# A change to a kernel

A Trainium2 kernel in raw Bass. Each change is traced through the code before it is run; then its result is given, and at the end why.

## The inputs

From the reference program:

~~~python
D_MODEL = 1024
BATCH = 1
SEQ = 512
DEPTH = 2
N_A_LAYERS = DEPTH // 2
N_B_LAYERS = DEPTH - N_A_LAYERS
EPS = 1e-6
CHUNK = 128
A_WIDTH = 2 * D_MODEL
A_GROUP_WIDTH = 256
A_GROUPS = A_WIDTH // A_GROUP_WIDTH
HEAD_DIM = 128
DILATED_GROUPS = ((128, 1), (512, 4), (2048, 16))
N_GROUPS = len(DILATED_GROUPS)
Q_HEADS_PER_GROUP = D_MODEL // HEAD_DIM
KV_HEADS_PER_GROUP = 2
Q_PER_KV = Q_HEADS_PER_GROUP // KV_HEADS_PER_GROUP
N_Q_HEADS = N_GROUPS * Q_HEADS_PER_GROUP
N_KV_HEADS = N_GROUPS * KV_HEADS_PER_GROUP
B_WIDTH = Q_HEADS_PER_GROUP * HEAD_DIM
BAND = 128
DEPTH_2 = 1
HEAD_DIM_2 = 64
FOX_HEADS = 8
DIFF_HEADS = 4
FOX_WIDTH = FOX_HEADS * HEAD_DIM_2
DIFF_WIDTH = DIFF_HEADS * 2 * HEAD_DIM_2
MIX_WIDTH = FOX_WIDTH + DIFF_WIDTH
IN_WIDTH = 3 * FOX_WIDTH + FOX_HEADS + 3 * DIFF_WIDTH
D_FF = ((8 * D_MODEL // 3 + 255) // 256) * 256
BLOCK_Q = 128
_drawn_inputs = setup_inputs
def setup_inputs(seed=0):
    out = dict(first_inputs(seed))
    for name, value in second_inputs(seed + 1).items():
        if name != "x":
            out[name + "_2"] = value
    return out
def setup_inputs(seed=0):
    import zlib
    import numpy as np
    out = dict(_drawn_inputs(seed))
    spreads = {}
    factors = {'a_ada_b': 8.0,
     'a_norm_g': 4.894,
     'a_sgu_g': 8.0,
     'a_b_spatial': 8.0,
     'kv_ada_b': 8.0,
     'kv_norm_g': 8.0,
     'k_norm_g': 8.0,
     'b_ada_b': 8.0,
     'b_norm_g': 8.0,
     'b_q_norm_g': 8.0,
     'ln1_g_2': 42.424,
     'ln2_g_2': 42.761,
     'b_f_2': 192.487,
     'fox_qk_g_2': 59.235,
     'diff_qk_g_2': 64.0,
     'diff_lam_2': 3.196,
     'diff_norm_g_2': 200.0}
    for name, (base, spread) in spreads.items():
        noise = np.random.default_rng([zlib.crc32(name.encode()), seed]).standard_normal(out[name].shape)
        drawn = base * np.exp(spread * noise) if base else spread * noise
        out[name] = __import__('jax').numpy.asarray(drawn.astype(out[name].dtype))
    for name, factor in factors.items():
        out[name] = (out[name] * factor).astype(out[name].dtype)
    return out
~~~

## The kernel

This version passes the check below. Parts that the changes do not touch are left out, as marked.

~~~python
import math
import numpy as np
import concourse.bass as bass
from concourse import mybir
from concourse.alu_op_type import AluOpType as ALU
F32 = mybir.dt.float32
F32R = mybir.dt.float32r
ACT = mybir.ActivationFunctionType
AX = mybir.AxisListType.X
P = 128
TOK = 512
TB = TOK // P
DM = 1024
KT = DM // P
EPS = 1e-6
AW = 2 * DM
AT = AW // P
GROUPS = 8
# ... lines 19 to 56 left out
def constants():
    i, j = np.arange(P)[:, None], np.arange(P)[None, :]
    ident = np.eye(P)
    ones = np.ones((P, P))
    half = np.kron(np.eye(2), np.ones((64, 64)))
# ... lines 62 to 71 left out
    slopes = np.broadcast_to(-np.array(SLOPES_B, np.float32), (P, 24))
    last = np.broadcast_to(np.array([EPS, 0.0, 0.0, 0.0]), (P, 4))
    tiles = [ident, ones, half, causal_t, np.where(d >= 0, d, FAR), np.where(i >= j, 0.0, -FAR), slopes, last]
    return [np.concatenate(part, axis=1).astype(np.float32) for part in (tiles, blocks)]
K_ID, K_ONE, K_HALF, K_TRI, K_DIST, K_MASK = 0, P, 2 * P, 3 * P, 4 * P, 4 * P + TOK
# ... lines 77 to 79 left out
def program(nc, d):
    base = 16512
    top = [base]
    def at(name, shape, off, dt=F32):
        return nc.alloc_sbuf_tensor_at(name, shape, dt, offset=off)
# ... lines 85 to 88 left out
    KB = 1024
# ... lines 90 to 108 left out
    v_sums = at("v_sums", [P, TB, GROUPS], take(128))
# ... lines 110 to 118 left out
    ident, ones, half_ones = consts[:, K_ID:K_ID + P], consts[:, K_ONE:K_ONE + P], consts[:, K_HALF:K_HALF + P]
# ... lines 120 to 132 left out
    big = top[0]
    v = at("v", [P, TB, AW], big)
    y_lo = at("y_lo", [P, TB, AW], big, F32R)
    y_hi = at("y_hi", [P, AT, TOK], big + 32 * KB, F32R)
    ada_up = [at(f"ada_up{s}", [P, 2, DM], big + 8 * KB * s) for s in range(UP)]
    ada_v = [at(f"ada_v{s}", [P, DM], big + 32 * KB + 4 * KB * s) for s in range(4)]
    x_n = at("x_n", [P, KT, TOK], big + 48 * KB)
    h_full = at("h_full", [P, KT, TOK], big + 48 * KB)
    csil = [at("csil0", [P, DM], big + 68 * KB), at("csil1", [P, DM], T[0])]
    ws_t = at("ws_t", [P, GROUPS, P], big + 64 * KB)
    ada_out = [at(f"ada_out{s}", [P, DM], off) for s, off in enumerate((off_ada, off_ada + 4 * KB, big + 64 * KB, big + 68 * KB))]
    b_sp = at("b_sp", [P, GROUPS, P], off_blocks)
    gelu_u = [at(f"gelu_u{s}", [P, TOK], T[2 + s]) for s in range(2)]
    tanh_z = at("tanh_z", [P, TOK], T[4])
    mixed = [at(f"mixed{s}", [P, TOK], T[5 + s]) for s in range(2)]
    v_stage = [at(f"v_stage{s}", [P, TB, P], T[7 + s]) for s in range(2)]
    v_sq = at("v_sq", [P, TB, 256], T[2])
    k_t = at("k_t", [P, NKV, TOK], big)
    v_b = at("v_b", [P, TB, NKV * P], big + 12 * KB)
    hk_hi = at("hk_hi", [P, KT, TOK], big + 24 * KB, F32R)
    hk_lo = at("hk_lo", [P, KT, TOK], big + 40 * KB, F32R)
    yb_hi = at("yb_hi", [P, QH, TOK], big + 24 * KB, F32R)
    yb_lo = at("yb_lo", [P, QH, TOK], big + 40 * KB, F32R)
    q_n = [[at(f"q_n{s}_{n}", [P, TOK], (big + 68 * KB, off_rstd, T[1])[n] if s == 0 else big + (56 + 2 * n) * KB) for n in range(3)]
           for s in range(2)]
    s_b = at("s_b", [P, 768], big + 62 * KB)
    p_t = at("p_t", [P, 768], big + 65 * KB)
    z_b = [at("z_b0", [P, TOK], T[2]), at("z_b1", [P, TOK], T[5])]
    z_t = at("z_t", [P, TOK], T[7])
    yb = at("yb", [P, TOK], T[8])
    blocks = at("blocks", [P, 9, P], off_blocks)
    qk = [[at(f"qk{s}_{n}", [P, TOK], big + (4 * s + n) * 2 * KB) for n in range(4)] for s in range(2)]
# ... lines 165 to 173 stand in the diff
    wf_lo = at("wf_lo", [P, KT, P], big + 60 * KB, F32R)
    gate_abs = at("gate_abs", [8, TOK], T[5])
    gate_exp = at("gate_exp", [8, TOK], T[5])
# ... lines 177 to 183 stand in the diff
    gu_hi = at("gu_hi", [P, FF1, TOK], big, F32R)
    gu_lo = at("gu_lo", [P, FF1, TOK], big + 32 * KB, F32R)
    tanh_g = [at(f"tanh_g{s}", [P, TOK], T[2 + s]) for s in range(2)]
    gu = [at(f"gu{s}", [P, TOK], T[4 + s]) for s in range(2)]
    G = [nc.alloc_psum_tensor(f"acc{n}", [P, TOK], F32) for n in range(4)]
    T0 = nc.alloc_psum_tensor("turn0", [P, TOK], F32)
    T1 = nc.alloc_psum_tensor("turn1", [P, TOK], F32)
    NB = nc.alloc_psum_tensor("norm", [P, TOK], F32)
    AD = nc.alloc_psum_tensor("ada", [P, TOK], F32)
    FIRST_V = ((G[0], T0, G[1], T1), (G[2], AD, G[3], NB))
    def sem(name):
        return nc.alloc_semaphore(name)
    vecs_loaded, consts_loaded, ws_loaded = sem("vecs_loaded"), sem("consts_loaded"), sem("ws_loaded")
    x_loaded = [sem("x_loaded0"), sem("x_loaded1")]
    small_loaded, blocks_loaded, stored = sem("small_loaded"), sem("blocks_loaded"), sem("stored")
    w_loaded = [sem("w_loaded0"), sem("w_loaded1")]
    c_loaded, c_spread_in, csil_ready = sem("c_loaded"), sem("c_spread_in"), sem("csil_ready")
    ada_loaded, ada_up_loaded = [sem("ada_loaded0"), sem("ada_loaded1")], [sem(f"ada_up_loaded{s}") for s in range(UP)]
    ada_v_loaded, ada_out_loaded = [sem(f"ada_v_loaded{s}") for s in range(4)], [sem(f"ada_out_loaded{s}") for s in range(4)]
    c2_loaded = sem("c2_loaded")
    w_first_loaded = [sem("w_first_loaded0"), sem("w_first_loaded1")]
    ada_done, mods_ready = sem("ada_done"), sem("mods_ready")
    up_done, up_out, gsa_done = sem("up_done"), sem("up_out"), sem("gsa_done")
    xn_done, one_ready = sem("xn_done"), sem("one_ready")
    hi_done, lo_done = sem("hi_done"), sem("lo_done")
    mm_done, acc_freed, v_gelu_done = sem("mm_done"), sem("acc_freed"), sem("v_gelu_done")
    gains_ready, ws_ready = sem("gains_ready"), sem("ws_ready")
    lam_part, lam_exp, lam_ready = sem("lam_part"), sem("lam_exp"), sem("lam_ready")
    sq_ready, sq_added, qsq_ready = sem("sq_ready"), sem("sq_added"), sem("qsq_ready")
    sum_done, ln_done, y0_done, half_done = sem("sum_done"), sem("ln_done"), sem("y0_done"), sem("half_done")
    newton_done, rstd_done = sem("newton_done"), sem("rstd_done")
    gs_done, hx_done, hhi_done, hlo_done = sem("gs_done"), sem("hx_done"), sem("hhi_done"), sem("hlo_done")
    hx_start = sem("hx_start")
    v_sums_done, v_stat_dve, v_stat_act = sem("v_sums_done"), sem("v_stat_dve"), sem("v_stat_act")
    v_staged, mix_done, mix_freed = sem("v_staged"), sem("mix_done"), sem("mix_freed")
    gelu_done, tanh_done, uz_done = sem("gelu_done"), sem("tanh_done"), sem("uz_done")
    y_done, yhi_done, ylo_done = sem("y_done"), sem("yhi_done"), sem("ylo_done")
    qk_done, s_freed, max_done, exp_done = sem("qk_done"), sem("s_freed"), sem("max_done"), sem("exp_done")
    inv_done, p_ready, turn_done = sem("inv_done"), sem("p_ready"), sem("turn_done")
    pt_act, pt_dve, pv_done = sem("pt_act"), sem("pt_dve"), sem("pv_done")
    z_exp, z_part = sem("z_exp"), sem("z_part")
# ... lines 225 to 231 stand in the diff
    tanhg_done, gz_done, guhi_done, gulo_done = sem("tanhg_done"), sem("gz_done"), sem("guhi_done"), sem("gulo_done")
    N_X0, N_X1, N_K, N_Q, N_X2, N_2 = 0, 1, 2, 8, 32, 33
    N_X3 = N_2 + 20
    def norm2(t, mi):
        return N_2 + 4 * t + max(0, t - 1) + mi
    def norm_d(a):
        return N_2 + (8, 13, 18, 19)[a]
    UNITS2 = [(kind, qb) for qb in range(TB) for kind in (2, 0, 1)]
    def ge(eng, semaphore, value):
        if not isinstance(value, int) or value > 0:
            eng.wait_ge(semaphore, value)
    def next_chunk(u, par):
        return (u, 1) if par == 0 else (u + 1, 0)
    def dilated(tile):
        return tile.rearrange("p (i r) -> p r i", r=4)
    def four(tile):
        return tile.rearrange("p (r i) -> p r i", r=4)
    def s_reads(u):
        before = sum(2 if kind == 2 else 1 for kind, qb in UNITS2[:u])
        return before, before % 2
    block = nc.Block()
    with block:
        @block.sync
        def _(sp):
            weights, ada_weights = d["weights"], d["ada"]
            def load(u, par, used=2048):
                src = weights[bass.ds(2 * u + par, 1), :, 0:used].rearrange("a p n -> p (a n)")
                sp.lower_ap_dma(src)
                ge(sp, lo_done, 2 * u + par - 3)
# ... lines 261 to 340 left out
        def _(pool):
# ... lines 342 to 345 left out
            def stage(j, par):
                ge(pool, mix_done, j - 1)
                nc.gpsimd.tensor_tensor(v_stage[par][:, :, :], v[:, :, bass.ds(j * P, P)],
                                        v_stat[:, 5, :].unsqueeze(2).broadcast_to([P, TB, P]), ALU.mult).then_inc(v_staged, 1)
# ... lines 350 to 379 left out
        def _(act):
            eps_col = consts[:, K_EPS:K_EPS + 1]
            def to_hi(u, par, used=2048):
# ... lines 383 to 385 left out
                nc.scalar.activation(w_hi[par][:, 0:used], w_raw[par][:, 0:used], ACT.Copy).then_inc(hi_done, 1)
            def rstd_start(k, total, count):
                act.wait_ge(sum_done, k + 1)
                ge(act, rstd_done, k)
# ... lines 390 to 406 left out
            act.dma_start(lam_rows[:, :], d["diff_lam_2"][0].rearrange("a b -> (a b)").partition_broadcast(P)).then_inc(small_loaded, 16)
            act.dma_start(bf_col[:, :], d["b_f_2"].rearrange("a h -> h a")).then_inc(small_loaded, 16)
            act.dma_start(wf_raw[:, :, :], d["forget"]).then_inc(small_loaded, 16)
            act.dma_start(csil[1][:, :], d["c_2"][0].partition_broadcast(P)).then_inc(c2_loaded, 16)
# ... lines 411 to 420 left out
            for kt in range(KT):
# ... lines 422 to 428 left out
                nc.scalar.activation(h_hi[:, kt, :], h_full[:, kt, :], ACT.Copy).then_inc(hhi_done, 1)
            act.dma_start(ws_t[:, :, :], d["spatial"]).then_inc(ws_loaded, 16)
            act.dma_start(b_sp[:, :, :], d["a_b_spatial"][0].rearrange("g t -> (g t)").partition_broadcast(P)
                          .rearrange("p (g t) -> p g t", g=GROUPS)).then_inc(small_loaded, 16)
            def v_chunk(u, par, first=False):
                n = 2 * u + par - W_V
                for hb in range(2):
                    act.wait_ge(mm_done, 4 * u + 2 * par + hb + 1)
                    if first:
# ... lines 438 to 445 left out
                    ge(act, v_sums_done, 2 * n + hb - 1)
# ... lines 447 to 469 left out
            def uz_pair(u):
                j = 2 * u - W_UZ
                for par in range(2):
                    to_hi(*next_chunk(u, par))
                    act.wait_ge(mm_done, 4 * u + 2 * par + 1)
                    ge(act, uz_done, j + par - 1)
                    nc.scalar.activation(gelu_u[par][:, :], G[2 * par][:, :], ACT.Gelu_apprx_tanh).then_inc(gelu_done, 1)
                    act.wait_ge(mm_done, 4 * u + 2 * par + 2)
                    ge(act, uz_done, j + par)
                    nc.scalar.activation(tanh_z[:, :], G[2 * par + 1][:, :], ACT.Tanh, scale=0.5).then_inc(tanh_done, 1)
                    act.wait_ge(y_done, j + par + 1)
                    nc.scalar.activation(y_hi[:, j + par, :], mixed[par][:, :], ACT.Copy).then_inc(yhi_done, 1)
# ... lines 482 to 506 left out
            def head(n, p, mho, attend, project):
# ... lines 508 to 519 left out
                def turn_copy(r):
                    act.wait_ge(turn_done, 4 * m + r + 1)
                    nc.scalar.activation(p_t[:, 0:TOK], T0[:, :], ACT.Copy).then_inc(pt_act, 1)
# ... lines 523 to 560 left out
            def out_round(n, p, mho):
                act.wait_ge(head_out, n - 1)
                nc.scalar.activation(yb_hi[:, mho + 4 * p, :], yb[:, :], ACT.Copy).then_inc(ybhi_done, 1)
# ... lines 564 to 572 left out
            for c in range(4):
                if c < 3:
                    to_hi(*divmod(W_OUTB + c + 2, 2))
                else:
                    act.wait_ge(wf_zeroed, 2)
                    act.wait_ge(small_loaded, 64)
                    nc.scalar.activation(wf_hi[:, :, 0:8], wf_raw[:, :, :], ACT.Copy).then_inc(wfhi_done, 1)
                for m in (2 * c, 2 * c + 1):
                    square_x(2, m, 2 * W_OUTB - 15 + m)
            rstd_start(N_X2, NB[:, :], DM)
            h_round(3, SHIFT_1, False, range(1))
            to_hi(*divmod(W_Q2 + 1, 2))
            h_round(3, SHIFT_1, False, range(1, KT))
            act.wait_ge(fg_done, 1)
            nc.scalar.activation(gate_abs[:, :], T0[0:8, :], ACT.Abs, bias=bf_col[:, :]).then_inc(fgate_act, 1)
            act.wait_ge(fgate_act, 1)
            nc.scalar.activation(gate_exp[:, :], gate_abs[:, :], ACT.Exp, scale=-1.0).then_inc(fgate_act, 1)
            act.preload_act_table_set("natural_log")
            act.wait_ge(fgate_act, 2)
            nc.scalar.activation(gate_ln[:, :], gate_exp[:, :], ACT.Ln, bias=ones[0:8, 0:1]).then_inc(fgate_act, 1)
            act.preload_act_table_set("natural_log_exp_and_others")
# ... lines 594 to 600 stand in the diff
            def diff_square(a):
                k = norm_d(a)
                act.wait_ge(pv2_done, 12 * a + 10)
                act.wait_ge(sum_done, k - 1)
                nc.scalar.activation(sq[k % 2][:, :], T1[:, :], ACT.Square).then_inc(qsq_ready, 1)
# ... lines 606 to 622 stand in the diff
                        kind, qb = UNITS2[u]
                        width = (qb + 1) * P
                        act.wait_ge(max2_done, n + 1)
                        for e in range(2 if kind == 2 else 1):
                            ex = nc.scalar.activation(s_2[n % 3][:, e, 0:width], s_2[n % 3][:, e, 0:width], ACT.Exp,
                                                      bias=stat2[:, 0, n % 2, e:e + 1], accum_out=stat2[:, 1, n % 2, e:e + 1])
                        ex.then_inc(exp2_done, 1)
                    if a >= 1 and u == 0:
                        diff_square(a - 1)
                    if a >= 1 and u == 2:
                        fox_round(a - 1)
                    if a >= 1 and u == 3:
                        diff_round(a - 1)
                    if t == 4 and u == 5:
                        to_hi(*divmod(W_OUT2 + 1, 2))
                    if project and u in (1, 4, 8) and (t, u) != (0, 1):
                        to_hi(*divmod(w0 + u // 4 + 1, 2))
                    if project and u in (1, 3, 5, 7):
                        k = norm2(t, u // 2)
                        act.wait_ge(mm_done, 2 * w0 + u // 2 + 1)
                        act.wait_ge(sum_done, k - 1)
                        nc.scalar.activation(sq[k % 2][:, :], G[u // 2 % 2][:, :], ACT.Square).then_inc(qsq_ready, 1)
                    if a >= 1 and u == 0:
# ... lines 646 to 654 stand in the diff
            rstd_start(norm_d(3), NB[:, :], P)
            fox_round(3)
            diff_round(3)
            for c in range(4):
                if c < 3:
                    to_hi(*divmod(W_OUT2 + c + 2, 2))
                for m in (2 * c, 2 * c + 1):
                    square_x(3, m, 2 * W_OUT2 - 15 + m)
            rstd_start(N_X3, NB[:, :], DM)
            h_round(4, SHIFT_2, False, range(1))
            to_hi(W_GU1 // 2, 1)
            h_round(4, SHIFT_2, False, range(1, KT))
            def gate_up(u, f, par, first):
                if not (isinstance(u, int) and par == 0):
                    to_hi(*next_chunk(u, par))
                act.wait_ge(mm_done, 4 * u + 2 * par + 1)
                ge(act, gulo_done, f + first - 1)
                nc.scalar.activation(tanh_g[par][:, :], G[2 * par][:, :], ACT.Tanh, scale=0.5).then_inc(tanhg_done, 1)
                act.wait_ge(acc_freed, 4 * u + 2 * par - 14)
                nc.scalar.activation(gu_hi[:, f, :], gu[par][:, :], ACT.Copy).then_inc(guhi_done, 1)
# ... lines 675 to 688 left out
        def _(dve):
# ... lines 690 to 693 left out
            def to_lo(u, par, used=2048):
                dve.wait_ge(hi_done, 2 * u + par - 1)
                ge(dve, lo_done, 2 * u + par - 2)
# ... lines 697 to 727 left out
            def h_scale(e, kt):
                ge(dve, hlo_done, 8 * e + kt - 1)
                stt(hx[kt % 2][:, :], x[:, kt, :], gscale[:, kt:kt + 1], x_rstd[:, :], ALU.mult, ALU.mult).then_inc(hx_done, 1)
            def x_norm(k, e, first):
# ... lines 732 to 737 left out
                dve.wait_ge(hx_start, first + 1)
# ... lines 739 to 754 left out
            def update_x(m, acc, gate, mm, n, dilate=False):
                dve.wait_ge(mm_done, mm)
                xm = dilated(x[:, m, :]) if dilate else x[:, m, :]
                stt(xm, four(acc) if dilate else acc, mods[:, bass.ds(m + gate, 1)], xm, ALU.mult, ALU.add).then_inc(acc_freed, n)
            def up_unit(kt):
# ... lines 760 to 764 left out
                pair = slice(2 * kt, 2 * kt + 2)
# ... lines 766 to 803 left out
            tri = consts[:, K_TRI:K_TRI + P].unsqueeze(1).broadcast_to([P, GROUPS, P])
# ... lines 805 to 812 left out
            dve.wait_ge(v_sums_done, 2 * GROUPS)
# ... lines 814 to 819 left out
            def uz_pair(u, cond):
                jj = 2 * u - W_UZ
                g = u - W_UZ // 2
                for par in range(2):
# ... lines 824 to 833 left out
                    stt(mix, (T0, T1)[par][:, :].rearrange("p (c t) -> p c t", c=TB), vecs[:, bass.ds(j + G_SGU, 1)],
                        b_sp[:, bass.ds(g, 1), :].broadcast_to([P, TB, P]), ALU.mult, ALU.add).then_inc(mix_freed, 1)
# ... lines 836 to 882 left out
            def head_output(n, p):
                dve.wait_ge(pv_done, 4 * (n - 1))
                nc.vector.tensor_tensor(yb[:, :], z_b[p][:, :], AD[:, :], ALU.mult).then_inc(head_out, 1)
# ... lines 886 to 888 left out
            def head(n, p, mh, mho, attend, project):
# ... lines 890 to 896 left out
                def z_divide(part, parts):
                    dve.wait_ge(z_part, 2 * n - 1)
                    s = slice(TOK // parts * part, TOK // parts * (part + 1))
# ... lines 900 to 903 left out
                def logits(r):
                    dve.wait_ge(qk_done, 4 * m + r + 1)
                    stt(s_b[:, 0:TOK], blocks[:, 3 - r:7 - r, :].rearrange("p b n -> p (b n)"), slope(0), G[2][:, :], ALU.mult, ALU.add)
                    for g in (1, 2):
                        last = stt(s_b[:, TOK + P * (g - 1):TOK + P * g], blocks[:, 6 + g, :], slope(g), G[3][:, P * (g - 1):P * g],
                                   ALU.mult, ALU.add)
                    last.then_inc(s_freed, 1)
# ... lines 911 to 917 left out
                def turn_copy(r):
                    dve.wait_ge(turn_done, 4 * m + r + 1)
                    nc.vector.tensor_copy(p_t[:, TOK:768], T1[:, 0:256]).then_inc(pt_dve, 1)
# ... lines 921 to 973 left out
            nc.vector.memset(gate_one[:, :], 1.0).then_inc(fgate_dve, 1)
            dve.wait_ge(fgate_act, 1)
            nc.vector.tensor_scalar(gate_min[:, :], T0[0:8, :], bf_col[:, :], 0.0, ALU.add, ALU.min).then_inc(fgate_dve, 1)
            dve.wait_ge(fgate_act, 3)
            dve.wait_ge(fgate_dve, 2)
            nc.vector.tensor_tensor(gate_log[:, :], gate_min[:, :], gate_ln[:, :], ALU.subtract).then_inc(fgate_dve, 1)
            dve.wait_ge(fgate_dve, 3)
            nc.vector.tensor_tensor_scan(cum[:, :], gate_one[:, :], gate_log[:, :], 0.0, ALU.mult, ALU.add).then_inc(fgate_dve, 1)
            def fox_rest(a):
                dve.wait_ge(mhi_done, 2 * a + 1)
                nc.vector.tensor_tensor(m_lo[:, a, :], AD[:, :], f32(m_hi[:, a, :]), ALU.subtract).then_inc(mlo_done, 1)
            def diff_norm(a):
                rstd_end(norm_d(a), NB[:, :], P)
                stt(d_out[:, :], T1[:, :], gains[:, 5:6], rstd[:, :], ALU.mult, ALU.mult).then_inc(d_done, 1)
            def diff_rest(a):
                dve.wait_ge(mhi_done, 2 * a + 2)
                nc.vector.tensor_tensor(m_lo[:, 4 + a, :], d_out[:, :], f32(m_hi[:, 4 + a, :]), ALU.subtract).then_inc(mlo_done, 1)
            def logits2(n):
                a, u = divmod(n, 12)
                kind, qb = UNITS2[u]
                width = (qb + 1) * P
                before, first = s_reads(u)
                sets = 2 if kind == 2 else 1
                dve.wait_ge(qk2_done, n + 1)
                for e in range(sets):
                    s, score = s_2[n % 3][:, e, 0:width], G[2 + (first + e) % 2][:, 0:width]
                    if kind == 2:
                        biased = stt(s, consts[:, K_DIST + TOK - width:K_DIST + TOK], -SLOPES_D[a], score, ALU.mult, ALU.add)
                    else:
                        biased = stt(s, score, c_col[:, qb, 2 * a + kind:2 * a + kind + 1], c_row[2 * a + kind][:, 0:width],
                                     ALU.add, ALU.subtract)
                    biased.then_inc(s2_freed, 1)
                dve.wait_ge(s2_freed, 16 * a + before + sets)
                if kind < 2:
                    s = s_2[n % 3][:, 0, width - P:width]
                    nc.vector.tensor_tensor(s, s, consts[:, K_MASK:K_MASK + P], ALU.add).then_inc(bias2_done, 1)
                    dve.wait_ge(bias2_done, 8 * a + sum(1 for e in UNITS2[:u + 1] if e[0] < 2))
                nc.vector.tensor_reduce(stat2[:, 0, n % 2, 0:sets], s_2[n % 3][:, 0:sets, 0:width], AX, ALU.max, negate=True)\
                    .then_inc(max2_done, 1)
            def weights2(n):
                a, u = divmod(n, 12)
                kind, qb = UNITS2[u]
                width = (qb + 1) * P
                sets = 2 if kind == 2 else 1
                dve.wait_ge(exp2_done, n + 1)
                i0 = 20 * a + u + sum(2 for e in UNITS2[:u] if e[0] == 2)
                nc.vector.reciprocal(stat2[:, 2, n % 2, 0:sets], stat2[:, 1, n % 2, 0:sets]).then_inc(inv2_done, 1)
                dve.wait_ge(inv2_done, i0 + 1)
                p1 = s_2[n % 3][:, 0, 0:width]
                if kind < 2:
                    nc.vector.tensor_scalar(p1, p1, stat2[:, 2, n % 2, 0:1], None, ALU.mult).then_inc(p2_ready, 1)
                else:
# ... lines 1026 to 1028 left out
                    stt(p1, s_2[n % 3][:, 1, 0:width], lam_inv[:, 0:1], p1, ALU.mult, ALU.add).then_inc(p2_ready, 1)
            for t in range(5):
# ... lines 1031 to 1033 left out
                for u in range(13):
                    n = 12 * a + u
                    if attend and u < 12:
                        logits2(n)
                    if attend and n >= 1 and u < 12:
                        weights2(n - 1)
                    if t == 0 and u == 4:
                        dve.wait_ge(c_turned, 1)
                        nc.vector.tensor_copy(c_col[:, :, :], T1[:, 0:32].rearrange("p (t h) -> p t h", t=TB)).then_inc(c_col_ready, 1)
                    if a >= 1 and u == 1:
                        diff_norm(a - 1)
                    if a >= 1 and u == 3:
                        fox_rest(a - 1)
                    if a >= 1 and u == 4:
                        diff_rest(a - 1)
                    if project and u in (3, 5, 7, 9):
                        mi = u // 2 - 1
                        rstd_end(norm2(t, mi), NB[:, :], 64)
                        stt(qk[t % 2][mi][:, :], G[mi % 2][:, :], gains[:, 1 + mi:2 + mi], rstd[:, :], ALU.mult, ALU.mult).then_inc(acc_freed, 1)
                    if project and u in (10, 12):
                        half = u // 2 - 5
                        dve.wait_ge(mm_done, 2 * w0 + half + 5)
                        nc.vector.tensor_copy(v_2[t % 2][:, 2 * half:2 * half + 2, :], G[half][:, :].rearrange("p (t n) -> p t n", t=2))\
# ... lines 1057 to 1063 stand in the diff
            diff_rest(3)
            for c in range(4):
                w = W_OUT2 + c
                for half in range(2):
                    update_x(2 * c + half, G[2 * (w % 2) + half][:, :], GATE_1, 2 * w + half + 1, 1)
                if c < 3:
                    to_lo(*divmod(w + 2, 2))
            gain(4, SCALE_2, G_LN2, 2)
            x_norm(N_X3, 4, 2)
            h_split(4, SHIFT_2, False)
            def gate_up(u, f, par, first):
                if not (isinstance(u, int) and par == 0):
                    to_lo(*next_chunk(u, par))
                dve.wait_ge(tanhg_done, f + first + 1)
                stt(tanh_g[par][:, :], tanh_g[par][:, :], 1.0, G[2 * par][:, :], ALU.add, ALU.mult).then_inc(acc_freed, 1)
                dve.wait_ge(mm_done, 4 * u + 2 * par + 2)
                dve.wait_ge(acc_freed, 4 * u + 2 * par - 15)
                stt(gu[par][:, :], tanh_g[par][:, :], 0.5, G[2 * par + 1][:, :], ALU.mult, ALU.mult).then_inc(acc_freed, 1)
                dve.wait_ge(guhi_done, f + first + 1)
                nc.vector.tensor_tensor(gu_lo[:, f, :], gu[par][:, :], f32(gu_hi[:, f, :]), ALU.subtract).then_inc(gulo_done, 1)
# ... lines 1084 to 1102 left out
        def _(pe):
            def mm(out, lhsT, rhs, start, stop):
                return nc.tensor.matmul(out, lhsT, rhs, start=start, stop=stop)
            def split(out, parts, n, pieces):
                for kt in pieces:
                    a_hi, a_lo, b_hi, b_lo = parts(kt)
                    mm(out, a_hi, b_hi, kt == 0, False)
                    mm(out, a_hi, b_lo, False, False)
                    last = mm(out, a_lo, b_hi, False, kt == n - 1)
                return last
            def columns(out, par, half, kts, hi, lo_kt, pieces=None):
# ... lines 1114 to 1116 left out
                for kt in pieces or range(kts):
                    a_hi, a_lo = wh[:, kt, P * half:P * half + P], wl[:, kt, P * half:P * half + P]
                    mm(out, a_hi, hi[:, kt, :], kt == 0, False)
                    mm(out, a_hi, lo_kt(kt), False, False)
                    last = mm(out, a_lo, hi[:, kt, :], False, kt == kts - 1)
                return last
            def h_lo_of(kt):
                return h_lo[:, kt, :]
            def rows(out, par, t, lo, n, pieces=range(KT), h=(h_hi, h_lo)):
                wh = w_hi[par][:, :].rearrange("p (k n) -> p k n", k=KT)
                wl = w_lo[par][:, :].rearrange("p (k n) -> p k n", k=KT)
                s = slice(P * t, P * t + P)
# ... lines 1129 to 1133 left out
            def first_chunk(e, w, outs, hi, lo_kt, freed):
# ... lines 1135 to 1137 left out
                for kt in range(KT):
                    h_ready(e, kt)
                    for half in range(2):
                        last = columns(outs[half][:, :], w % 2, half, KT, hi, lo_kt, (kt,))
                        if kt == KT - 1:
                            last.then_inc(mm_done, 1)
            def add_squares(k, norm, sq=sq):
                pe.wait_ge(sq_added, 6 * k + 6)
                pe.wait_ge(newton_done, norm)
                mm(NB[:, :], ones, sq_sum[:, :], True, False)
                pe.wait_ge(sq_ready, 8 * k + 8)
                mm(NB[:, :], ones, sq[1][:, :], False, True).then_inc(sum_done, 1)
            pe.wait_ge(one_ready, 1)
            pe.wait_ge(c_loaded, 16)
            for n in range(2):
                mm(G[n][:, :], one_row[:, :], c_in[:, TOK * n:TOK * n + TOK], True, True).then_inc(c_spread_in, 1)
            pe.wait_ge(consts_loaded, 16)
            pe.wait_ge(sq_added, KT - 2)
            mm(NB[:, :], ones, sq_first[0][:, :], True, False)
            pe.wait_ge(sq_ready, KT)
            mm(NB[:, :], ones, sq_first[KT - 1][:, :], False, True).then_inc(sum_done, 1)
            def v_pair(u):
                n = 2 * u - W_V
                for par in range(2):
                    chunk_ready(u, par)
                    for hb in range(2):
                        ge(pe, v_gelu_done, 4 * u + 2 * par + hb - 3)
                        for t in range(2):
                            last = rows(G[2 * par + hb][:, 256 * t:256 * t + 256], par, 2 * hb + t, 0, 256)
                        last.then_inc(mm_done, 1)
            pe.wait_ge(csil_ready, 2)
            for kt in range(KT):
                pe.wait_ge(hx_done, kt + 1)
                for par in range(2):
                    if kt == 0:
                        pe.wait_ge(w_first_loaded[par], 16)
                    for t in range(TB):
                        last = mm(FIRST_V[par][t][:, 0:256], h_full[:, kt, P * t:P * t + P], w_first[par][:, kt, :], kt == 0, kt == KT - 1)
                        if kt == KT - 1 and t % 2 == 1:
                            last.then_inc(mm_done, 1)
# ... lines 1178 to 1180 left out
            def uz_pair(u):
                jj = 2 * u - W_UZ
                for par in range(2):
# ... lines 1184 to 1192 left out
                    ge(pe, mix_freed, j - 1)
                    for c in range(TB):
                        mixed_c = mm((T0, T1)[par][:, P * c:P * c + P], v_stage[par][:, c, :], ws_t[:, u - W_UZ // 2, :], True, True)
# ... lines 1196 to 1200 left out
            def out_a(u, first=False):
                for par in range(2):
# ... lines 1203 to 1205 left out
                    for piece in (range(KT), range(KT, AT - 2), range(AT - 2, AT)):
                        if first and par == 0:
                            pe.wait_ge(ylo_done, piece[-1] + 1)
                        last = columns(G[2 * par][:, :], par, 0, AT, y_hi, lambda kt: y_lo[:, :, P * kt:P * kt + P], piece)
                    last.then_inc(mm_done, 2)
# ... lines 1211 to 1216 left out
            def k_squares(c, half):
                pe.wait_ge(qsq_ready, 2 * c + half + 1)
                pe.wait_ge(newton_done, N_K + 2 * c + half)
                mm(NB[:, :], ones, sq[half][:, :], True, True).then_inc(sum_done, 1)
            for c in range(NKV // 2):
# ... lines 1222 to 1231 left out
                for half in range(2):
                    if c > 0:
                        pe.wait_ge(acc_freed, 2 * w + half - 17)
                    for t in range(2):
                        last = rows(G[2 + half][:, 256 * t:256 * t + 256], 1, 2 * half + t, 0, 256, h=(hk_hi, hk_lo))
                    last.then_inc(mm_done, 1)
# ... lines 1238 to 1241 left out
            def head(n, p, attend, project, prior):
# ... lines 1243 to 1251 left out
                def squares(mi):
                    pe.wait_ge(qsq_ready, k + mi - N_Q + NKV + 1)
                    pe.wait_ge(newton_done, k + mi)
                    mm(NB[:, :], ones, sq[0][:, :], True, True).then_inc(sum_done, 1)
                def scores(r):
# ... lines 1257 to 1260 left out
                    s = slice(P * r, P * r + P)
                    mm(G[2][:, :], q_n[q][0][:, s], k_t[:, q, :], True, True)
                    mm(G[3][:, 0:P], q_n[q][1][:, s], k_t[:, 2 + q, s], True, True)
                    mm(G[3][:, P:2 * P], q_n[q][2][:, s], k_t[:, 4 + q, s], True, True).then_inc(qk_done, 1)
                def turn(r):
                    pe.wait_ge(p_ready, 4 * m + r + 1)
                    for b in range(6):
                        bank = T0[:, P * b:P * b + P] if b < 4 else T1[:, P * (b - 4):P * (b - 3)]
                        turned = nc.tensor.transpose(bank, s_b[:, P * b:P * b + P], ident)
# ... lines 1270 to 1297 left out
            def values(m, q, r):
                pe.wait_ge(pt_act, 4 * m + r + 1)
                pe.wait_ge(pt_dve, 4 * m + r + 1)
                for b in range(6):
                    block_v, g = (b, 0) if b < 4 else (r, b - 3)
                    last = mm(AD[:, P * r:P * r + P], v_b[:, block_v, P * (2 * g + q):P * (2 * g + q + 1)], p_t[:, P * b:P * b + P],
                              b == 0, b == 5)
                last.then_inc(pv_done, 1)
# ... lines 1306 to 1321 left out
            def output(w0, hi, lo_kt, lo_made, rest, early):
                late = tuple(kt for kt in range(KT) if kt not in early)
                for c, kts in ((1, early), (0, rest), (1, late), (2, range(KT)), (3, range(KT))):
                    w = w0 + c
                    chunk_ready(*divmod(w, 2))
                    if c == 0:
                        pe.wait_ge(lo_made, KT)
                    for half in range(2):
                        if c >= 2:
                            pe.wait_ge(acc_freed, 2 * w + half - 19)
                        last = columns(G[2 * (w % 2) + half][:, :], w % 2, half, KT, hi, lo_kt, kts)
                        if kts is not early:
                            last.then_inc(mm_done, 1)
            pe.wait_ge(s_freed, 4 * QH)
            output(W_OUTB, yb_hi, yb_lo_of, yblo_done, (7,), (0, 4))
            add_squares(2, N_X2)
            pe.wait_ge(wflo_done, 1)
            chunk_ready(*divmod(W_Q2, 2))
            pe.wait_ge(acc_freed, 2 * W_Q2 - 17)
            for kt in range(KT):
                h_ready(3, kt)
                gates = split(T0[:, :], lambda kt: (wf_hi[:, kt, :], wf_lo[:, kt, :], h_hi[:, kt, :], h_lo[:, kt, :]), KT, (kt,))
                last = columns(G[0][:, :], W_Q2 % 2, 0, KT, h_hi, h_lo_of, (kt,))
            gates.then_inc(fg_done, 1)
            last.then_inc(mm_done, 1)
# ... lines 1347 to 1360 stand in the diff
                for b in range(UNITS2[n % 12][1] + 1):
                    turned = nc.tensor.transpose(T0[:, P * b:P * b + P], s_2[n % 3][:, 0, P * b:P * b + P], ident)
                turned.then_inc(turn2_done, 1)
# ... lines 1364 to 1390 stand in the diff
                w0 = W_Q2 + 3 * t
                a = t - 1
                attend, project = t >= 1, t < 4
                for u in range(12):
                    n = 12 * a + u
                    if attend:
# ... lines 1397 to 1404 stand in the diff
                            values2(n - 3)
                    if t == 0 and u == 4:
                        pe.wait_ge(fgate_dve, 4)
# ... lines 1408 to 1417 stand in the diff
                        mi, w = u // 2, w0 + u // 4
                        par = w % 2
                        if u % 4 == 0:
                            pe.wait_ge(lo_done, w - 1)
                        if u == 10 or (u % 2 == 0 and mi < 5):
                            pe.wait_ge(acc_freed, 2 * w0 + mi - 17)
                        if mi < 4:
                            last = columns(G[mi % 2][:, :], par, mi % 2, KT, h_hi, h_lo_of, range(4 * (u % 2), 4 * (u % 2) + 4))
                        else:
                            last = rows(G[mi % 2][:, 256 * (u % 2):256 * (u % 2) + 256], par, u - 8, 0, 256)
                        if u % 2 == 1:
                            last.then_inc(mm_done, 1)
                    if t == 0 and u in (2, 4, 6, 8):
                        head_squares(norm2(t, u // 2 - 1), half_ones)
                    if t == 4:
                        half = u % 2
                        if u < 2:
                            pe.wait_ge(lo_done, W_OUT2 - 1)
                            pe.wait_ge(acc_freed, 2 * W_OUT2 + half - 17)
                        pe.wait_ge(mlo_done, 4 if u < 8 else 6)
                        columns(G[half][:, :], W_OUT2 % 2, half, KT, m_hi, m_lo_of, ((0, 4, 1, 5, 2, 6)[u // 2],))
# ... lines 1439 to 1445 stand in the diff
            head_squares(norm_d(3), ones)
            values2(46)
            values2(47)
            pe.wait_ge(s2_freed, 64)
            output(W_OUT2, m_hi, m_lo_of, mlo_done, (3, 7), (0, 4, 1, 5))
            add_squares(3, N_X3)
            def gate_up(u, pars=range(2)):
                for par in pars:
                    chunk_ready(u, par)
                    for half in range(2):
                        pe.wait_ge(acc_freed, 4 * u + 2 * par + half - 19)
                        columns(G[2 * par + half][:, :], par, half, KT, h_hi, h_lo_of).then_inc(mm_done, 1)
            def gu_lo_of(kt):
                return gu_lo[:, kt, :]
            first_chunk(4, W_GU1, G, h_hi, h_lo_of, 2 * W_GU1 - 19)
            gate_up(W_GU1 // 2, (1,))
            with pe.Fori(W_GU1 // 2 + 1, W_DN1 // 2) as u:
                gate_up(u)
            def down(u, first=False):
                for par in range(2):
                    chunk_ready(u, par)
                    pe.wait_ge(acc_freed, 4 * u + 2 * par - 18)
                    for piece in (range(FF1 - 2), range(FF1 - 2, FF1)):
                        if first and par == 0:
                            pe.wait_ge(gulo_done, piece[-1] + 1)
                        last = columns(G[2 * par][:, :], par, 0, FF1, gu_hi, gu_lo_of, piece)
                    last.then_inc(mm_done, 2)
# ... lines 1473 to 1477 left out
            for w in range(W_DN2, W_END):
# ... lines 1479 to 1481 left out
                for piece in (range(FF2 - 2), range(FF2 - 2, FF2)) if w == W_DN2 else (range(FF2),):
                    if w == W_DN2:
                        pe.wait_ge(gulo_done, FF1 + piece[-1] + 1)
                    for half in range(2):
                        last = columns(G[2 * (w % 2) + half][:, :], w % 2, half, FF2, gu_hi, gu_lo_of, piece)
                        if piece[-1] == FF2 - 1:
                            last.then_inc(mm_done, 1)
INPUTS = ["c", "c_2", "a_b_spatial", "diff_lam_2", "b_f_2"]
def layout(inputs):
# ... lines 1491 to 1502 left out
    def gate_up(first, n):
        for f in range(first, first + n):
# ... lines 1505 to 1541 left out
    rows = [src[name].reshape(-1, P) for name in ("a_norm_g", "kv_norm_g", "b_norm_g", "ln1_g_2", "ln2_g_2", "a_sgu_g",
                                                  "k_norm_g", "b_q_norm_g", "diff_norm_g_2")]
    rows += [np.concatenate([src[name][0]] * 2, axis=1) for name in ("fox_qk_g_2", "diff_qk_g_2")]
    rows += [np.stack([mod_biases[name][P * j:P * j + P] for name, j in MOD_COLUMNS])]
    tiles, blocks = constants()
    arrays = {name: src[name] for name in INPUTS}
    arrays.update(weights=weights, ada=np.stack(ada[FIRST_MODS:]), ada_first=ada_first, vecs=np.concatenate(rows, axis=0).T, tiles=tiles, blocks=blocks,
# ... lines 1549 to 1551 left out
def kernel(**inputs):
# ... lines 1553 to 1556 left out
    d = {n[3:]: nc.dram_tensor(n, a.shape, mybir.dt.from_np(a.dtype), kind="ExternalInput").ap() for n, a in arrays.items()}
    d["out"] = nc.dram_tensor("out", (P, KT, TOK), F32, kind="ExternalOutput").ap()
# ... lines 1559 to 1561 left out
~~~

## The check

Each version is built for the chip and then run in the instruction-level simulator with its race detector on. The run must end, and the outputs must be finite and agree with the reference within bounds. A version can fail by a data race, a semaphore race, a deadlock, NaN or inf, wrong values, a read of memory that it has not written, or a refusal by the build. The simulator fills memory that was never written with NaN and refuses most reads of bytes that still belong to an earlier tile.

## Change 1, to the kernel above

~~~diff
--- before.py
+++ after.py
@@ -165,9 +165,11 @@
     v_2 = [at(f"v2{s}", [P, TB, 2 * P], big + (16 + 4 * s) * KB) for s in range(2)]
     m_hi = at("m_hi", [P, KT, TOK], big + 24 * KB, F32R)
     m_lo = at("m_lo", [P, KT, TOK], big + 40 * KB, F32R)
-    c_row = [at(f"c_row{n}", [P, TOK], big + (24 + 16 * (n % 2) + n // 2 * 2) * KB) for n in range(8)]
+    c_rows = [at(f"c_rows{kind}", [P, 4, TOK], big + (24 + 16 * kind) * KB) for kind in range(2)]
+    c_row = [c_rows[n % 2][:, n // 2, :] for n in range(8)]
+    cum_dram = nc.dram_tensor("cum_rows", (8, TOK), F32, kind="Internal").ap()
     s_2 = [at(f"s_2{s}", [P, 2, TOK], off) for s, off in enumerate((big + 56 * KB, big + 60 * KB, off_blocks))]
-    pt_2 = [at(f"pt_2{s}", [P, TOK], big + 64 * KB + 2 * KB * s) for s in range(2)]
+    pt_2 = [at(f"pt_2{s}", [P, TOK], big + 64 * KB + 2 * KB * s) for s in range(3)]
     lam_rows = at("lam_rows", [P, 256], T[8])
     lam_prod = at("lam_prod", [P, 128], T[8] + KB)
     wf_hi = at("wf_hi", [P, KT, P], big + 56 * KB, F32R)
@@ -177,7 +179,7 @@
     gate_ln = at("gate_ln", [8, TOK], T[5])
     gate_min = at("gate_min", [8, TOK], T[7])
     gate_log = at("gate_log", [8, TOK], T[7])
-    gate_one = at("gate_one", [8, TOK], big + 68 * KB)
+    gate_one = at("gate_one", [8, TOK], big + 70 * KB)
     cum = at("cum", [8, TOK], T[8])
     d_out = at("d_out", [P, TOK], T[7])
     assert big + 72 * KB <= 229344, big
@@ -225,7 +227,7 @@
     head_out, ybhi_done, yblo_done = sem("head_out"), sem("ybhi_done"), sem("yblo_done")
     wf_zeroed, wfhi_done, wflo_done, fg_done = sem("wf_zeroed"), sem("wfhi_done"), sem("wflo_done"), sem("fg_done")
     fgate_act, fgate_dve, c_turned, c_col_ready = sem("fgate_act"), sem("fgate_dve"), sem("c_turned"), sem("c_col_ready")
-    c_spread, c_row_ready = sem("c_spread"), sem("c_row_ready")
+    cum_stored, c_row_loaded = sem("cum_stored"), sem("c_row_loaded")
     qk2_done, s2_freed, bias2_done, max2_done, exp2_done = sem("qk2_done"), sem("s2_freed"), sem("bias2_done"), sem("max2_done"), sem("exp2_done")
     inv2_done, p2_ready, turn2_done, pt2_done, pv2_done = sem("inv2_done"), sem("p2_ready"), sem("turn2_done"), sem("pt2_done"), sem("pv2_done")
     d_done, mhi_done, mlo_done = sem("d_done"), sem("mhi_done"), sem("mlo_done")
@@ -594,7 +596,7 @@
             def turn2_copy(n):
                 act.wait_ge(turn2_done, n + 1)
                 width = (UNITS2[n % 12][1] + 1) * P
-                nc.scalar.activation(pt_2[n % 2][:, 0:width], T0[:, 0:width], ACT.Copy).then_inc(pt2_done, 1)
+                nc.scalar.activation(pt_2[n % 3][:, 0:width], T0[:, 0:width], ACT.Copy).then_inc(pt2_done, 1)
             def fox_round(a):
                 act.wait_ge(pv2_done, 12 * a + 12)
                 nc.scalar.activation(m_hi[:, a, :], AD[:, :], ACT.Copy).then_inc(mhi_done, 1)
@@ -606,17 +608,22 @@
             def diff_round(a):
                 act.wait_ge(d_done, a + 1)
                 nc.scalar.activation(m_hi[:, 4 + a, :], d_out[:, :], ACT.Copy).then_inc(mhi_done, 1)
-            def spread_copy(n):
-                act.wait_ge(c_spread, n + 1)
-                nc.scalar.activation(c_row[n][:, :], (T0, T1)[n % 2][:, :], ACT.Copy).then_inc(c_row_ready, 1)
+            def spread_load():
+                act.wait_ge(cum_stored, 16)
+                for kind in range(2):
+                    rows = cum_dram.rearrange("(a k) t -> k a t", k=2)[kind]
+                    act.dma_start(c_rows[kind][:, :, :], rows.partition_broadcast(P)).then_inc(c_row_loaded, 16)
             for t in range(5):
                 w0 = W_Q2 + 3 * t
                 a = t - 1
                 attend, project = t >= 1, t < 4
                 for u in range(12):
                     n = 12 * a + u
-                    if t == 0 and u >= 6:
-                        spread_copy(u - 6)
+                    if t == 0 and u == 4:
+                        act.wait_ge(fgate_dve, 4)
+                        act.dma_start(cum_dram, cum[:, :]).then_inc(cum_stored, 16)
+                    if t == 0 and u == 6:
+                        spread_load()
                     if attend and n >= 2:
                         turn2_copy(n - 2)
                     if attend:
@@ -646,9 +653,6 @@
                         rstd_start(norm_d(a - 1), NB[:, :], P)
                     if project and u in (2, 4, 6, 8):
                         rstd_start(norm2(t, u // 2 - 1), NB[:, :], 64)
-                if t == 0:
-                    spread_copy(6)
-                    spread_copy(7)
             turn2_copy(46)
             diff_square(3)
             turn2_copy(47)
@@ -1057,7 +1061,7 @@
                             .then_inc(acc_freed, 1)
                 if t == 0:
                     dve.wait_ge(c_col_ready, 1)
-                    dve.wait_ge(c_row_ready, GROUPS)
+                    dve.wait_ge(c_row_loaded, 32)
             weights2(47)
             diff_norm(3)
             fox_rest(3)
@@ -1347,14 +1351,17 @@
             def scores2(n):
                 a, u = divmod(n, 12)
                 kind, qb = UNITS2[u]
+                if kind == 1:
+                    return
                 before, first = s_reads(u)
-                for e in range(2 if kind == 2 else 1):
+                for e in range(2):
                     if 16 * a + before + e >= 2:
                         pe.wait_ge(s2_freed, 16 * a + before + e - 1)
-                    half = slice(64 * e, 64 * e + 64) if kind == 2 else slice(64 * kind, 64 * kind + 64)
-                    qt, kt_ = (qk[a % 2][2], qk[a % 2][3]) if kind == 2 else (qk[a % 2][0], qk[a % 2][1])
-                    score = mm(G[2 + (first + e) % 2][:, 0:(qb + 1) * P], qt[half, P * qb:P * qb + P], kt_[half, 0:(qb + 1) * P], True, True)
-                score.then_inc(qk2_done, 1)
+                    half = slice(64 * e, 64 * e + 64)
+                    score = mm(G[2 + e][:, 0:(qb + 1) * P], qk[a % 2][kind][half, P * qb:P * qb + P], qk[a % 2][kind + 1][half, 0:(qb + 1) * P],
+                               True, True)
+                    if kind == 0 or e == 1:
+                        score.then_inc(qk2_done, 1)
             def turn2(n):
                 pe.wait_ge(p2_ready, n + 1)
                 ge(pe, pt2_done, n)
@@ -1364,27 +1371,28 @@
             def values2(n):
                 a, u = divmod(n, 12)
                 kind, qb = UNITS2[u]
+                if kind == 0:
+                    return
                 pe.wait_ge(pt2_done, n + 1)
-                if u == 1:
+                if u == 2:
                     ge(pe, mlo_done, 2 * a - 1)
                 if u == 0:
                     pe.wait_ge(acc_freed, 2 * (W_Q2 + 3 * a) - 10)
                     ge(pe, d_done, a)
+                q = slice(P * qb, P * qb + P)
                 for b in range(qb + 1):
-                    pt = pt_2[n % 2][:, P * b:P * b + P]
+                    s = slice(P * b, P * b + P)
                     if kind == 2:
-                        out, vt = T1[:, P * qb:P * qb + P], v_2[a % 2][:, b, P:2 * P]
+                        last = mm(T1[:, q], v_2[a % 2][:, b, P:2 * P], pt_2[n % 3][:, s], b == 0, b == qb)
                     else:
-                        out, vt = AD[64 * kind:64 * kind + 64, P * qb:P * qb + P], v_2[a % 2][:, b, 64 * kind:64 * kind + 64]
-                    last = mm(out, vt, pt, b == 0, b == qb)
-                last.then_inc(pv2_done, 1)
+                        for e in range(2):
+                            half = slice(64 * e, 64 * e + 64)
+                            last = mm(AD[half, q], v_2[a % 2][:, b, half], pt_2[(n - 1 + e) % 3][:, s], b == 0, b == qb)
+                last.then_inc(pv2_done, 1 if kind == 2 else 2)
             def head_squares(k, lhs):
                 pe.wait_ge(qsq_ready, k - N_2 + 31)
                 pe.wait_ge(newton_done, k)
                 mm(NB[:, :], lhs, sq[k % 2][:, :], True, True).then_inc(sum_done, 1)
-            def spread(n):
-                ge(pe, c_row_ready, n - 1)
-                mm((T0, T1)[n % 2][:, :], ident[0:8, n:n + 1].broadcast_to([8, P]), cum[:, :], True, True).then_inc(c_spread, 1)
             def m_lo_of(kt):
                 return m_lo[:, kt, :]
             for t in range(5):
@@ -1397,8 +1405,6 @@
                         if u == 0:
                             pe.wait_ge(acc_freed, 2 * w0 - 18)
                         scores2(n)
-                        if n == 2:
-                            pe.wait_ge(c_row_ready, GROUPS)
                         if n >= 2:
                             turn2(n - 2)
                         if n >= 3:
@@ -1408,10 +1414,6 @@
                         for b in range(TB):
                             turned = nc.tensor.transpose(T1[:, 8 * b:8 * b + 8], cum[:, P * b:P * b + P], ident[0:8, 0:8])
                         turned.then_inc(c_turned, 1)
-                    if t == 0 and u >= 5:
-                        if u == 5:
-                            pe.wait_ge(c_col_ready, 1)
-                        spread(u - 5)
                     if t > 0 and project and u in (2, 4, 6, 8):
                         head_squares(norm2(t, u // 2 - 1), half_ones)
                     if project and (t > 0 or u >= 2):
@@ -1439,7 +1441,7 @@
                     if a >= 1 and u == 0:
                         head_squares(norm_d(a - 1), ones)
                 if t == 0:
-                    spread(7)
+                    pe.wait_ge(c_col_ready, 1)
             turn2(46)
             values2(45)
             turn2(47)
~~~

### Trace

1. Hunks, in order.
 - c_row becomes views of c_rows[kind], [P,4,TOK], at big+24K and big+40K. A DRAM scratch cum_rows (8,512) is added. pt_2 gets three slots, at big+64K, +66K and +68K.
 - gate_one moves to big+70K.
 - c_spread and c_row_ready become cum_stored and c_row_loaded.
 - turn2_copy writes pt_2[n % 3].
 - ACT drops the spread copies. It stores cum by DMA at t=0,u=4 and loads it back broadcast at u=6.
 - DVE waits c_row_loaded 32 at the end of t=0.
 - scores2 returns for kind 1, and for kind 0 issues both heads' matmuls, G[2] then G[3], each incrementing qk2_done.
 - values2 returns for kind 0. For kind 1 it does both halves of AD and adds 2.
 - PE loses spread and two waits on c_row_ready. It waits c_col_ready at the end of t=0.

2. c_row addresses. Old row n sat at 24+16*(n%2)+(n//2)*2 KB. c_rows[n%2][:, n//2, :] has 2 KB rows from 24+16*(n%2). The addresses are identical.

3. pt_2[2] covers big+68K to +70K and gate_one covers +70K to +72K, at the limit that `assert big + 72 * KB <= 229344` already checks. The two do not overlap. s_2[1] ends at +64K, so it is clear as well.

4. The DMA round trip. Is cum complete when stored? ACT waits `fgate_dve, 4`, which the scan increments, and `cum_stored, 16` is the full count before the load. c_row_loaded takes two DMAs of 16 and is only awaited at the total of 32, so no partial count is used. The view "(a k) t -> k a t" at [kind] gives rows kind, kind+2, kind+4, kind+6, that is c_row[2a+kind], matching `c_row[2 * a + kind]`. The destination bytes held yb_hi and yb_lo, whose last PE reads are in output(W_OUTB). The forget gate matmuls come after those on PE, matmuls complete in order, and fgate_dve 4 follows fg_done. This is ordered.

5. Removed PE waits. T1 is read by the c_col copy. PE now waits c_col_ready at the end of t=0, before values2(0) writes T1. T0's gate readers precede fgate_dve 4, which PE awaits at u=4. The c_row loads are consumed only by DVE, which waits for them itself. Closed.

6. Score banks. UNITS2 runs kinds 2,0,1 per qb. s_reads gives kind 0 before=4qb+2, first=0, and kind 1 before=4qb+3, first=1. logits2 therefore reads G[2] for kind 0 and G[3] for kind 1, matching `G[2 + e]`. Operands are qk[0],qk[1] for kind 0 and qk[2],qk[3] for kind 2. At u=4 the waits are s2_freed 5 and 6, both supplied by logits2(3). qk2_done counts 1,2,3 for units 0,1,2 and rises 4,5,6 for units 3,4,5. Counts agree.

7. Values. values2(2) runs in PE iteration 5 and reads pt_2[1] (unit 1) and pt_2[2] (unit 2). The next writer of pt_2[1] is turn2_copy(4), which waits turn2_done 5. That comes from turn2(4) in PE iteration 6, after values2(2). Safe. pv2_done: u=9 brings the count to 10 (three triples of 3, plus 1), matching diff_square's 12a+10. u=11 brings it to 12. The AD halves are different quadrants, so their start flags do not clear each other's bits.

8. s_2 slots. Who protects s_2[n % 3] when logits2(n) overwrites unit n-3? In the old code, logits2(n) waited `qk2_done, n + 1`, and scores2(n) was issued in PE iteration n, after turn2(n-3) in iteration n-1. The qk2_done wait therefore implied that the transpose had read the slot. Now for kind 1 the scores of n are issued in iteration n-1, ahead of that iteration's turn2(n-3). Does something else give the order?

9. By hand, a=0, n=5 (kind 1, qb 1). PE iteration 4: scores2(4) issues the G[2] matmul (qk2_done 5) and the G[3] matmul (qk2_done 6), then `turn2(2)` transposes s_2[2][:, 0, 0:128]. DVE logits2(5) waits qk2_done 6, already met by the G[3] matmul, and stt writes s_2[2][:, 0, 0:256].

10. Other paths into logits2(5). DVE order before it is weights2(2), logits2(4), weights2(3). weights2(3) waits exp2_done 4, the exp of unit 3 in ACT iteration 3, which follows turn2_copy(1) and so only turn2(1). turn2_copy(2) is in ACT iteration 4, before exp(4), and DVE needs exp(4) only in weights2(4), after logits2(5). s2_freed and bias2_done are DVE's own counts. rstd_end at u=3 depends on head_squares of PE iteration 2. Nothing reaches turn2(2).

11. The reverse direction: turn2(2) waits p2_ready 3 (weights2(2)) and pt2_done 2, and nothing makes DVE hold logits2(5) until it is done. The read and the write are unordered. The engines have independent streams and synchronise only by semaphores, as the Trainium skill's architecture overview states.

12. Same pattern elsewhere. n=8 writes s_2[2] against turn2(5), and DVE's u=7 rstd_end needs only PE iteration 6. n=11 against turn2(8): DVE's u=10 wait on mm_done is met in PE iteration 9, still before iteration 10's turn2(8). n=14 against turn2(11) has diff_norm at u=1 only from a=1, covering PE iteration 12, not 13. Kind 0 and kind 2 units keep the old protection, since their scores are issued in their own iteration.

13. Deadlock check. scores2(4)'s second matmul needs logits2(3), which needs qk2_done 4 from PE iteration 3. values2(12a+2) needs mlo_done 2a-1 from fox_rest at DVE u=3, before PE iteration 5 needs it, and fox_round needs pv2_done from PE iteration u=2. No cycle appears.

14. Weighing. The DMA rework, bank choice, counts and pt_2 rotation close. The hoisted kind 1 scores remove the only order between turn2(n-3)'s read and logits2(n)'s write of one s_2 slot, first at n=5. The missing edge is present on every schedule. Bad values would need actual overlap, so a report by the race detector is expected first.

Verdict before the run: it fails with a data race (chance of passing: 6 in 100).

### Result

The version failed with a data race.

~~~text
RaceCondition: Single-core race (core 0)
WRITE(s_22_164) without proper synchronization with prior op READ(s_22_164) which is PE instruction #4051, but this WRITE is only synchronized with PE instructions through #4050.
Prior Instruction I-8101 :  PE Matmult wait:S[pt2_done]>=2 out=[dt.float32@turn0_set:[[512, 128], [1, 128]]] in=[dt.float32@consts_62_set:[[1180, 128], [1, 128]], dt.float32@s_22_164_set:[[1024, 128], [1, 128]]] start_tensor_calc=True stop_tensor_calc=True is_transpose=True tile_size=(128, 128) tile_position=(0, 0)  update:S[turn2_done]++1
Current Instruction I-4144 : DVE TensorScalarPtr wait:S[qk2_done]>=6 out=[dt.float32@s_22_164_set:[[1024, 128], [1, 256]]] in=[dt.float32@acc3_set:[[512, 128], [1, 256]], dt.float32@c_col_75_set+9:[[32, 128], [1, 1]], dt.float32@c_rows1_161_set:[[2048, 128], [1, 256]]] op0=AluOpType.add reverse0=False op1=AluOpType.subtract reverse1=False apply_transpose=False is_tensor_scalar_addr=False is_scalar_tensor_tensor=True is_tensor_tensor_scan=False negate_second_output=False  update:S[s2_freed]++1
~~~

## Trying a fix

Steps 8 to 11 found it: PE #4051 is `turn2(2)` reading s_22_164, and the DVE write under `qk2_done` >= 6 is `logits2(5)`. With the three s_2 slots kept, a repair must order each kind 1 write after `turn2(n-3)`, covering step 12's repeats; waiting on `turn2_done` keeps the paired scores.

~~~diff
--- before.py
+++ after.py
@@ -1000,4 +1000,6 @@
                 sets = 2 if kind == 2 else 1
                 dve.wait_ge(qk2_done, n + 1)
+                if kind == 1:
+                    ge(dve, turn2_done, n - 2)
                 for e in range(sets):
                     s, score = s_2[n % 3][:, e, 0:width], G[2 + (first + e) % 2][:, 0:width]
~~~

`turn2_done` reaches n - 2 when `turn2(n-3)` completes, so the slot has been read before `logits2(n)` writes it; n = 2 needs no wait. `turn2(n-3)` needs `weights2(n-3)` and `turn2_copy(n-4)`, both issued before the new wait can block them, so no cycle should form. Later increments come from PE in order. The remaining risk is a second fault after n = 5, perhaps in left-out lines, but the counts and the pt_2 rotation close on paper. Chance of passing: 88 in 100.

The patched version passed the check.

The run confirms that the patched version passes in the simulator; it was not run on a chip. It does not test any hunk of the change alone. The patch cures the fault and keeps the paired scores. It gives up only the chance for a kind 1 logits write to start before `turn2(n-3)` has completed. Kinds 0 and 2 need no such wait, since their scores are issued in their own iteration.

## Why change 1 failed

A semaphore wait orders a write after the increments that it counts and after what the signalling engine had completed or waited for before them. It does not cover an instruction that stands later on that engine. In the passing kernel unit 5's scores were issued in iteration 5, after `turn2(2)`, so the `qk2_done` wait covered the read as well.

The deciding rule comes from the code and the message. A chip is exposed too: the Trainium skill's overview calls unsynchronised access to the same memory a real hazard. Corrupted values on a chip: not run.

The trace in hindsight. The forecast was right, by the true cause. Step 9 decided it, and steps 10 and 11 ruled out the other paths. Recounts agree: s2_freed 5 and 6 for unit 4, pv2_done 10 at u=9. The patched version adds only the turn2_done wait for kind 1, and its pass settles in the simulator, for the hunks taken together, the doubts over the DMA round trip, the three pt_2 slots, the banks and deadlock. The further cases of step 12 (n=8, 11, 14) are covered by the same added wait. Steps 10 and 12 rest in part on the body of `rstd_end` and on the start of the DVE loop, which are left out; for n=5 the message bears out that no path orders the pair.

To carry over. When an instruction that signals a semaphore is hoisted ahead of another instruction of its engine, list every buffer whose reuse that semaphore guarded by program order. Here `qk2_done` also told DVE that `turn2(n-3)` had read the s_2 slot.
